# Transformer block: forget-gated attention, windowed pooling, product-key gated feed-forward layer

A Trainium2 kernel in raw Bass, and a series of changes to it. Each change is traced through the code, then its result is given.

The kernel walks one `stages` list: a first normalisation, 25 weight projections with attention heads, pooling and sums of squares placed inside and between them, a second normalisation and the early up-projections. Retrieval rounds, stored up-projections and a streamed down-projection follow in hardware loops. Every weight of the 25 projections and the up-projections is loaded by the Sync queue into `raw`, split into a high part by the Scalar engine and a low part by the Pool engine, and used by the Tensor engine as three matmuls in `three`. Up to the early up-projections, banks 0 and 1 hold projections, bank 2 sums of squares and pool mixes, bank 3 the attention products, and banks 4 to 7 scores, transposes and values. All ordering between engines comes from explicit semaphore counts, and the Vector engine orders many of its own steps through `dve_done`.

## The inputs

The reference program's inputs, by name, type and shape:

~~~text
x: float32 [1, 512, 1024]
norm1_g: float32 [1, 1024]
w_in: float32 [1, 1024, 2056]
b_forget: float32 [1, 8]
q_norm_g: float32 [1, 8, 64]
k_norm_g: float32 [1, 8, 64]
w_pool: float32 [1, 4, 128, 128]
pool_scale: float32 [1, 512]
w_out: float32 [1, 1024, 1024]
norm2_g: float32 [1, 1024]
w_query: float32 [1, 1024, 2048]
peer_sub_keys: float32 [1, 2, 128, 128]
expert_u: float32 [1, 16384, 1024]
expert_v: float32 [1, 16384, 1024]
~~~

## The kernel

This version passes the check below. Parts that the changes do not touch are left out, as marked.

~~~python
import concourse.bass as bass
from concourse import mybir
from contextlib import ExitStack
F32 = mybir.dt.float32
F32R = mybir.dt.float32r
U32 = mybir.dt.uint32
ALU = mybir.AluOpType
ACT = mybir.ActivationFunctionType
AX = mybir.AxisListType
P = 128
T = 512
D = 1024
KD = D // P
TB = T // P
HEADS, DH = 8, 64
WINDOWS = (2, 4, 8, 16)
PH = 8
TOPK = 16
NKEY = 128
NCH = 128
PAD = 16
EPS = 1e-6
LOWEST = -3.0e38
VALUES = (0, 1, 5, 6)
F_W = 2
QK_W = (3, 4) + tuple(range(7, 13))
POOL_W, OUT_W, EARLY_W = 13, 17, 25
UP_EARLY = 4
QUERY_W = EARLY_W + UP_EARLY
RAW, SPLIT = 2, 2
ROUND_Q, ROUND_U = 4, 8
ROUND_W = ROUND_Q + ROUND_U
ROUNDS = 2 * PH // ROUND_Q
UP_RETR = ROUNDS * ROUND_U
SOFT_TURNS = (1, 1, 1)
UP_SOFT = 2 * sum(SOFT_TURNS)
UP_GATE = 16
UP_REST = 6
STORED = UP_EARLY + UP_RETR + UP_SOFT + UP_GATE + UP_REST
SOFT_W = QUERY_W + ROUNDS * ROUND_W
GATE_W = SOFT_W + UP_SOFT
REST_W = GATE_W + UP_GATE
EXP_W = REST_W + UP_REST
U_LAG = SOFT_W - (UP_EARLY + UP_RETR)
BODIES = NCH - STORED >> 1
GROUP = 4
GROUPS = T // GROUP // UP_GATE
GATE_TURNS = UP_GATE // TB // 2
PIECES = 4
PIECE = NCH // PIECES
C_ID, C_MASK, C_IOTA, C_BLOCK, C_ONES, C_CNT, C_EPS = 0, 128, 256, 384, 512, 640, 704
N_CONST = 705
G1, G2, QG, KG, PS, BF = 0, 8, 16, 20, 24, 28
N_VEC = 29
def program(nc, xT, wst, vecs, consts, w_pool, keysT, uT, v, out):
    g_dram = nc.dram_tensor("gates_dram", (NCH, P, T), F32, kind="Internal").ap()
    a_dram = nc.dram_tensor("a_dram", (STORED, P, T), F32, kind="Internal").ap()
    f_dram = nc.dram_tensor("forget_dram", (HEADS, T), F32, kind="Internal").ap()
    ctx = ExitStack()
    with ctx:
        def sb(name, shape, dt=F32, where=ctx):
            return where.enter_context(nc.sbuf_tensor(name, shape, dt))
        def sem(name):
            return ctx.enter_context(nc.semaphore(name))
        cst = sb("cst", [P, N_CONST])
        vec = sb("vec", [P, N_VEC])
        x = sb("x", [P, KD, T])
        hh = sb("hh", [P, KD, T], F32R)
        hl = sb("hl", [P, KD, T], F32R)
        raw = sb("raw", [P, RAW, D])
        wh = sb("wh", [P, SPLIT, D], F32R)
        wl = sb("wl", [P, SPLIT, D], F32R)
        act_a = sb("act_a", [P, 2, T])
        norms = ExitStack()
# ... lines 75 to 77 left out
        norms.close()
        slotT = sb("slotT", [P, 3, T])
        mixers = ExitStack()
        mh = sb("mh", [P, KD, T], F32R, mixers)
        ml = sb("ml", [P, KD, T], F32R, mixers)
        qn = sb("qn", [P, 4, T], where=mixers)
        kn = sb("kn", [P, 4, T], where=mixers)
        vs = sb("vs", [P, TB, T], where=mixers)
        pr = sb("pr", [P, 2, TB, T], where=mixers)
        pT = sb("pT", [P, 2, 1280], where=mixers)
        nf = sb("nf", [P, 2, T], where=mixers)
        zc = sb("zc", [P, 2, T], where=mixers)
        sq = sb("sq", [P, 2, T], where=mixers)
        pad = sb("pad", [P, 3, PAD + T], where=mixers)
        pm = sb("pm", [P, T], where=mixers)
        newt = sb("newt", [P, T], where=mixers)
        fg = sb("fg", [HEADS, 3, T], where=mixers)
        rmax = sb("rmax", [P, 2, TB], where=mixers)
        nmax = sb("nmax", [P, 2, TB], where=mixers)
        rsum = sb("rsum", [P, 2, TB], where=mixers)
        rrec = sb("rrec", [P, 2, TB], where=mixers)
        wp = sb("wp", [P, 4, P], where=mixers)
        mixers.close()
        retr = ExitStack()
        keys = sb("keys", [P, 2, NKEY], where=retr)
        qh = sb("qh", [P, 2, T], where=retr)
        sc = sb("sc", [P, 4, TB, NKEY], where=retr)
        sc2 = sb("sc2", [P, TB, NKEY], where=retr)
        kv = sb("kv", [P, 2, TB, TOPK], where=retr)
        ku = sb("ku", [P, 2, TB, TOPK], U32, where=retr)
# ... lines 108 to 138 left out
        bank = [ctx.enter_context(nc.psum_tensor(f"bank{i}", [P, T], F32)) for i in range(8)]
        GP = 2
        SS, PV = 2, 3
        S_BANK, PT_BANK = 4, 6
        ident = cst[:, C_ID:C_ID + P]
        iota = cst[:, C_IOTA:C_IOTA + P]
        block_ones = cst[:, C_BLOCK:C_BLOCK + P]
        ones = cst[:, C_ONES:C_ONES + P]
        mask = cst[:, C_MASK:C_MASK + P]
        in_consts, in_pool, in_keys = sem("in_consts"), sem("in_pool"), sem("in_keys")
        in_x = [sem(f"in_x{i}") for i in range(4)]
        raw_in = [sem(f"raw_in{i}") for i in range(RAW)]
        w_hi, w_lo, w_used = sem("w_hi"), sem("w_lo"), sem("w_used")
        sq_ready, sq_used = sem("sq_ready"), sem("sq_used")
        var_ready, ln_ready, root_ready = sem("var_ready"), sem("ln_ready"), sem("root_ready")
        h_ready, h_hi, h_lo = sem("h_ready"), sem("h_hi"), sem("h_lo")
        g_ready, g_hi, g_lo = sem("g_ready"), sem("g_hi"), sem("g_lo")
        early_scaled, early_done = sem("early_scaled"), sem("early_done")
        zc_ready, zc_used, v_saved = sem("zc_ready"), sem("zc_used"), sem("v_saved")
        f_taken, f_abs, f_ln, f_done, f_stored = (sem("f_taken"), sem("f_abs"), sem("f_ln"), sem("f_done"),
                                                  sem("f_stored"))
        nf_in = [sem("nf_in0"), sem("nf_in1")]
        s_ready, s_masked, e_ready, p_scaled = sem("s_ready"), sem("s_masked"), sem("e_ready"), sem("p_scaled")
        pt_ready, pt_saved, pv_ready = sem("pt_ready"), sem("pt_saved"), sem("pv_ready")
        att_hi, att_lo = sem("att_hi"), sem("att_lo")
        pool_prod, pool_hi, pool_lo, x1_ready = sem("pool_prod"), sem("pool_hi"), sem("pool_lo"), sem("x1_ready")
        out_done = sem("out_done")
        sc_prod, sc_ready, sc_used = sem("sc_prod"), sem("sc_ready"), sem("sc_used")
        gd_ready, ge_ready, sel_ready = sem("gd_ready"), sem("ge_ready"), sem("sel_ready")
        tr_ready, tr_saved = sem("tr_ready"), sem("tr_saved")
        oh_ready, oh_used, gp_used = sem("oh_ready"), sem("oh_used"), sem("gp_used")
        gp_stored = [sem("gp_stored0"), sem("gp_stored1")]
        a_out = [sem("a_out0"), sem("a_out1")]
        at_in = [sem("at_in0"), sem("at_in1")]
        w_ready, v_hi, v_lo = sem("w_ready"), sem("v_hi"), sem("v_lo")
        y_ready, y_added = sem("y_ready"), sem("y_added")
        vraw_in = [sem("vraw_in0"), sem("vraw_in1")]
        gt_in = [sem("gt_in0"), sem("gt_in1")]
        dve_done = sem("dve_done")
        stored = sem("stored")
        FREE_BANKS, FREE_SC, FREE_OH, FREE_A, FREE_V, FREE_W, FREE_Y, FREE_SUM = 2, 4, 2, 16, 2, 2, 2 * KD, KD
        def score(h, at=(0, 0, 3, 5)):
            return [(k, "score", (h, b)) for b, k in enumerate(at)] + [(5, "scale", h)]
        def head(h, n, *more):
            inner = score(h + 1) + [(1, "transpose", (h, 2))] + list(more)
            return [("transpose", (h, 0), []), ("transpose", (h, 1), []),
                    ("proj", n, sorted(inner, key=lambda item: item[0]))]
        stages = [("norm1", 0, [])] + [("proj", n, []) for n in (*VALUES[:2], F_W, *QK_W[:2])]
        stages += [("proj", VALUES[2], []), ("ss", 0, []), ("proj", VALUES[3], []), ("ss", 1, [])]
        stages += [("proj", QK_W[2], []), ("proj", QK_W[3], score(0))]
        stages += head(0, QK_W[4], (6, "ss", 2)) + [("proj", QK_W[5], [(1, "ss", 3)]), ("pv", 0, [])]
        stages += head(1, QK_W[6], (6, "ss", 4)) + [("pv", 1, [])]
        stages += head(2, QK_W[7], (6, "ss", 5)) + [("pv", 2, [])]
        stages += head(3, POOL_W, (6, "ss", 6)) + [("pv", 3, [])]
        stages += head(4, POOL_W + 1, (6, "ss", 7), (7, "mean", 0)) + [("pv", 4, [])]
        stages += head(5, POOL_W + 2, (6, "mean", 1), (6, "poolmix", 0)) + [("pv", 5, [])]
        stages += head(6, POOL_W + 3, (6, "mean", 2), (6, "poolmix", 1)) + [("pv", 6, [])]
        stages += [("transpose", (7, g), []) for g in range(3)] + [("pv", 7, [])]
        stages += [("mean", 3, []), ("poolmix", 2, []), ("poolmix", 3, [])]
        stages += [("proj", OUT_W + m, []) for m in range(KD)] + [("norm2", 0, []), ("early", 0, [])]
        in_turn = [s for what, i, inner in stages for s in [(w, j) for _, w, j in inner] + [(what, i)]]
        SCORED = [n for n in range(QUERY_W) for what, i, inner in stages
                  if (what, i) == ("proj", n) and any(w == "scale" for _, w, _ in inner)]
        def kind(n):
            return ("f" if n == F_W else "v" if n in VALUES else "qk" if n in QK_W else "pool" if n < OUT_W
                    else "out")
        def z_of(n):
            return QK_W.index(n) if n in QK_W else n - POOL_W + len(QK_W)
        def bank_of(n):
            return n % 2
        def taken(n):
            return {"f": (f_taken, 1), "out": (x1_ready, n - OUT_W + 1)}.get(kind(n)) or (zc_ready, z_of(n) + 1)
        SQ_QK, SQ_OUT = KD, 2 * KD
        PT_AT = ((0, 512), (512, 384), (896, 384))
        KEY_AT = (0, 512, 896, 1152)
        block = ctx.enter_context(nc.Block())
        @block.sync
        def _(sp):
# ... lines 217 to 221 left out
            for n in range(QUERY_W):
# ... lines 223 to 233 left out
                if n >= RAW:
                    sp.wait_ge(w_lo, n - RAW + 1)
                sp.dma_start(raw[:, n % RAW, :], wst[n] if n < EARLY_W else uT[n - EARLY_W])\
                  .then_inc(raw_in[n % RAW], 16)
            def load_w(n, static, src):
                sp.wait_ge(w_lo, n - (RAW - 1))
                sp.dma_start(raw[:, static % RAW, :], src.rearrange("a p n -> p (a n)"))\
                  .then_inc(raw_in[static % RAW], 16)
# ... lines 242 to 247 left out
            def load_u(n, static, row):
                load_w(n, static, uT[bass.ds(row, 1)])
# ... lines 250 to 271 left out
            def load_down(it, g, j):
                c, q = it * 2 + (g * STORED + j), it * 4 + (2 * g + j)
                sp.wait_ge(v_lo, q + 1)
                sp.dma_start(vraw[:, j, :], v[bass.ds(c, 1)].rearrange("a p n -> p (a n)")).then_inc(vraw_in[j], 16)
                sp.wait_ge(w_ready, q + 1)
                sp.dma_start(gt[:, j, :], g_dram[bass.ds(c, 1)].rearrange("a p n -> p (a n)")).then_inc(gt_in[j], 16)
                if g == 0:
                    sp.dma_start(old_a[:, j, :], a_dram[bass.ds(c, 1)].rearrange("a p n -> p (a n)"))\
                      .then_inc(at_in[j], 16)
            def body(it, last=False):
                load_down(it, 0, 0)
                load_down(it, 0, 1)
                if not last:
                    for j in range(2):
                        load_w(it * 2 + (EXP_W + 2 + j), EXP_W + j, uT[bass.ds(it * 2 + (STORED + 2 + j), 1)])
                load_down(it, 1, 0)
                load_down(it, 1, 1)
# ... lines 289 to 295 left out
        def _(pool):
            def split_lo(n, slot_raw, slot):
                pool.wait_ge(w_hi, n + 1)
                pool.tensor_tensor(wl[:, slot, :], raw[:, slot_raw, :], wh[:, slot, :].bitcast(F32), ALU.subtract)\
                    .then_inc(w_lo, 1)
            def split_v(it, g, j):
                s = 2 * g + j
                pool.wait_ge(v_hi, it * 4 + (s + 1))
                pool.tensor_tensor(vl[:, s, :], vraw[:, j, :], vh[:, s, :].bitcast(F32), ALU.subtract)\
                    .then_inc(v_lo, 1)
            for n in range(QUERY_W):
                split_lo(n, n % RAW, n % SPLIT)
            with pool.Fori(0, ROUNDS) as it:
                for k in range(ROUND_W):
                    split_lo(it * ROUND_W + (QUERY_W + k), (QUERY_W + k) % RAW, (QUERY_W + k) % SPLIT)
            with pool.Fori(0, (EXP_W - SOFT_W) // 2) as it:
                for j in range(2):
                    split_lo(it * 2 + (SOFT_W + j), (SOFT_W + j) % RAW, (SOFT_W + j) % SPLIT)
            for j in range(2):
                split_lo(EXP_W + j, (EXP_W + j) % RAW, (EXP_W + j) % SPLIT)
            pool.sem_inc(v_lo, FREE_V)
            def body(it, last=False):
                for g in range(2):
                    for j in range(2):
                        split_v(it, g, j)
                    if g == 0 and not last:
                        for j in range(2):
                            split_lo(it * 2 + (EXP_W + 2 + j), (EXP_W + j) % RAW, (EXP_W + j) % SPLIT)
            with pool.Fori(0, BODIES - 1) as it:
                body(it)
            body(BODIES - 1, last=True)
        @block.scalar
        def _(act):
            def split_hi(n, static, round_):
                act.wait_ge(raw_in[static % RAW], round_ * 16)
                if static >= SPLIT:
                    act.wait_ge(w_used, n - (SPLIT - 1))
                act.activation(wh[:, static % SPLIT, :], raw[:, static % RAW, :], ACT.Copy).then_inc(w_hi, 1)
            def square(i, src):
                if i >= 2:
                    act.wait_ge(sq_used, i - 1)
                act.activation(sq[:, i % 2, :], src, ACT.Square).then_inc(sq_ready, 1)
            roots = 0
            for what, i in in_turn:
                if what == "norm1":
                    for k in range(KD):
                        act.wait_ge(in_x[k // 2], 16)
                        square(k, x[:, k, :])
                elif what == "proj":
                    n = i
                    split_hi(n + 2, n + 2, (n + 2) // RAW + 1)
# ... lines 347 to 353 left out
                    elif kind(n) in ("qk", "pool"):
# ... lines 355 to 358 left out
                        elif z == 0:
                            act.wait_ge(h_lo, KD)
                        act.activation(zc[:, z % 2, :], bank[bank_of(n)][:, :], ACT.Copy).then_inc(zc_ready, 1)
                        if kind(n) == "qk":
                            act.wait_ge(zc_ready, z + 1)
                            square(SQ_QK + z, zc[:, z % 2, :])
                    elif kind(n) == "out":
                        m = n - OUT_W
                        act.wait_ge(x1_ready, m + 1)
                        square(SQ_OUT + m, x[:, m, :])
                        act.wait_ge(g_ready, m + 1)
                        act.activation(mh[:, m, :], zc[:, m % 2, :], ACT.Copy).then_inc(g_hi, 1)
                elif what == "poolmix":
                    act.wait_ge(pool_prod, i + 1)
                    act.wait_ge(in_consts, 32)
                    act.activation(hh[:, i, :], bank[SS][:, :], ACT.Copy, scale=vec[:, PS + i:PS + i + 1])\
                       .then_inc(pool_hi, 1)
                elif what == "score":
                    h, b = i
                    act.wait_ge(s_masked, TB * h + b + 1)
# ... lines 379 to 381 left out
                elif what == "transpose":
                    h, g = i
                    at, size = PT_AT[g]
                    act.wait_ge(pt_ready, 3 * h + g + 1)
                    if h >= 2:
                        act.wait_ge(pv_ready, h - 1)
                    act.activation(pT[:, h % 2, at:at + size], bank[PT_BANK + (3 * h + g) % 2][:, 0:size],
                                   ACT.Copy).then_inc(pt_saved, 1)
                elif what == "pv":
                    rows = slice(DH * (i % 2), DH * (i % 2) + DH)
                    act.wait_ge(pv_ready, i + 1)
                    act.activation(hh[rows, 4 + i // 2, :], bank[PV][rows, :], ACT.Copy).then_inc(att_hi, 1)
                if what in ("norm1", "ss", "norm2"):
                    act.wait_ge(var_ready, roots + 1)
                    act.activation(root[:, :], var[:, :], ACT.Ln).then_inc(ln_ready, 1)
                    act.wait_ge(ln_ready, roots + 1)
                    act.activation(root[:, :], root[:, :], ACT.Exp, scale=-0.5).then_inc(root_ready, 1)
                    roots += 1
                if what in ("norm1", "norm2"):
                    base, dst = (0, mh) if what == "norm1" else (KD, hh)
                    for k in range(KD):
                        if what == "norm1" and k in (0, 2):
                            split_hi(k // 2, k // 2, 1)
                        act.wait_ge(h_ready, base + k + 1)
                        if what == "norm2" and k == 0:
                            act.wait_ge(w_used, EARLY_W)
                        if what == "norm2" and k in (0, 4):
                            n = EARLY_W + 2 + k // 4
                            split_hi(n, n, n // RAW + 1)
                        act.activation(dst[:, k, :], zc[:, k % 2, :], ACT.Copy).then_inc(h_hi, 1)
                if what == "early":
                    act.sem_inc(out_done, FREE_BANKS)
# ... lines 414 to 416 left out
                    for i in range(UP_EARLY):
# ... lines 418 to 424 left out
                        act.dma_start(a_dram[i], act_a[:, i % 2, :]).then_inc(a_out[i % 2], 16)
                    act.dma_start(keys[:, :, :], keysT).then_inc(in_keys, 16)
            def next_hi(n, static, rounds):
                split_hi(n + 2, static + 2, rounds + ((static + 2) // RAW + 1))
            def gelu(n, static, slot):
                act.wait_ge(w_used, n + 1)
                act.activation(act_a[:, slot, :], bank[static % 2][:, :], ACT.Gelu).then_inc(out_done, 1)
            def up_stored(n, static, rounds, turn, j):
                act.wait_ge(a_out[j], turn * 16 + FREE_A)
                gelu(n, static, j)
                next_hi(n, static, rounds)
                act.wait_ge(out_done, n + (FREE_BANKS + 1 - QUERY_W))
                act.dma_start(a_dram[bass.ds(turn * 2 + j, 1)].rearrange("a p n -> p (a n)"), act_a[:, j, :])\
                   .then_inc(a_out[j], 16)
# ... lines 439 to 451 left out
            def ups_stored(first, turns):
                with act.Fori(0, turns) as it:
                    for j in range(2):
                        up_stored(it * 2 + (first + j), first + j, it, it + (first - U_LAG) // 2, j)
# ... lines 456 to 480 left out
            def split_v(it, g, j):
                s = 2 * g + j
                act.wait_ge(vraw_in[j], it * 32 + 16 * (g + 1))
                act.wait_ge(y_ready, it * 16 + KD * (g + 1))
                act.activation(vh[:, s, :], vraw[:, j, :], ACT.Copy).then_inc(v_hi, 1)
            def body(it, last=False):
                split_v(it, 0, 0)
                split_v(it, 0, 1)
                for j in range(2):
                    act.wait_ge(w_ready, it * 4 + (j + 1))
                    gelu(it * 2 + (EXP_W + j), EXP_W + j, j)
                    if not last:
                        next_hi(it * 2 + (EXP_W + j), EXP_W + j, it)
                split_v(it, 1, 0)
                split_v(it, 1, 1)
            with act.Fori(0, BODIES - 1) as it:
                body(it)
            body(BODIES - 1, last=True)
        @block.tensor
        def _(pe):
            def three(dst, ah, al, bh, bl, start, stop):
                pe.matmul(dst, ah, bh, start=start, stop=False)
                pe.matmul(dst, ah, bl, start=False, stop=False)
                return pe.matmul(dst, al, bh, start=False, stop=stop)
            def project(dst, s, right_h, right_l, between=None):
                for k in range(KD):
                    if between is not None:
                        between(k)
                    last = three(dst, wh[:, s, k * P:(k + 1) * P], wl[:, s, k * P:(k + 1) * P],
                                 right_h[:, k, :], right_l[:, k, :], k == 0, k == KD - 1)
                last.then_inc(w_used, 1)
            def sum_square(i, weights, start, stop):
                pe.wait_ge(sq_ready, i + 1)
                pe.matmul(bank[SS][:, :], weights, sq[:, i % 2, :], start=start, stop=stop).then_inc(sq_used, 1)
            pe.wait_ge(in_consts, 32)
            last_in_bank = {}
            def run(what, i, inner):
                if what == "norm1":
                    for k in range(KD):
                        sum_square(k, ones, k == 0, k == KD - 1)
                elif what == "proj":
                    n, kd = i, kind(i)
                    pe.wait_ge(w_lo, n + 1)
                    if kd == "v":
                        pair = VALUES.index(n)
                        pe.wait_ge(h_lo, 2 * pair + 2)
                        for b in range(TB):
                            for kk in range(2):
                                k = 2 * pair + kk
                                at, w = slice(b * P, (b + 1) * P), slice(kk * T, (kk + 1) * T)
                                last = three(bank[S_BANK + b][:, :], mh[:, k, at], ml[:, k, at],
                                             wh[:, n % SPLIT, w], wl[:, n % SPLIT, w], k == 0, k == KD - 1)
                        last.then_inc(w_used, 1)
                        return
                    if bank_of(n) in last_in_bank:
                        pe.wait_ge(*taken(last_in_bank[bank_of(n)]))
                    last_in_bank[bank_of(n)] = n
                    if n == F_W:
                        pe.wait_ge(h_lo, KD)
                    def between(k):
                        if n == OUT_W and k < 4:
                            pe.wait_ge(pool_lo, k + 1)
                        elif n == OUT_W:
                            pe.wait_ge(att_lo, 2 * (k - 4) + 2)
                        for at, w, j in inner:
                            if at == k:
                                run(w, j, [])
                    project(bank[bank_of(n)][:, :], n % SPLIT, *((hh, hl) if kd == "out" else (mh, ml)), between)
                    if n > OUT_W:
                        sum_square(SQ_OUT + n - OUT_W - 1, ones, n == OUT_W + 1, False)
                elif what == "ss":
                    pe.wait_ge(var_ready, 1 + i)
                    sum_square(SQ_QK + i, block_ones, True, True)
                elif what == "poolmix":
                    pe.wait_ge(zc_used, 9 + i)
                    if i:
                        pe.wait_ge(pool_lo, i)
                    else:
                        pe.wait_ge(var_ready, 9)
                        pe.wait_ge(in_pool, 16)
                    pe.matmul(bank[SS][:, :], wp[:, i, :], pm[:, :], start=True, stop=True).then_inc(pool_prod, 1)
                elif what == "score":
                    h, b = i
                    c, m = h // 2, TB * h + b
                    rows = slice(DH * (h % 2), DH * (h % 2) + DH)
                    pe.wait_ge(zc_used, 2 * c + 2)
                    if m >= 2:
                        pe.wait_ge(s_masked, m - 1)
                    else:
                        pe.wait_ge(v_saved, TB)
                    pe.matmul(bank[S_BANK + m % 2][:, 0:(b + 1) * P], qn[rows, c, b * P:(b + 1) * P],
                              kn[rows, c, 0:(b + 1) * P], start=True, stop=True).then_inc(s_ready, 1)
                elif what == "transpose":
# ... lines 574 to 577 left out
                    if m >= 2:
                        pe.wait_ge(pt_saved, m - 1)
                    for at, (key, b) in enumerate(pieces):
                        last = pe.transpose(bank[PT_BANK + m % 2][:, at * P:(at + 1) * P],
                                            pr[:, h % 2, b, key * P:(key + 1) * P], ident)
                    last.then_inc(pt_ready, 1)
                elif what == "pv":
                    h = i
                    pe.wait_ge(pt_saved, 3 * h + 3)
# ... lines 587 to 592 left out
                                         start=(key == 0), stop=(key == TB - 1))
                    last.then_inc(pv_ready, 1)
                elif what == "norm2":
                    sum_square(SQ_OUT + KD - 1, ones, False, True)
                elif what == "early":
                    for j in range(UP_EARLY):
                        pe.wait_ge(w_lo, EARLY_W + j + 1)
                        project(bank[S_BANK + j][:, :], (EARLY_W + j) % SPLIT, mh, ml,
                                (lambda k: pe.wait_ge(g_lo, k + 1)) if j == 0 else None)
            for stage in stages:
                run(*stage)
            pe.wait_ge(h_lo, 2 * KD)
            pe.wait_ge(in_keys, 16)
            def turn(n, static, between=None):
                pe.wait_ge(w_lo, n + 1)
                pe.wait_ge(out_done, n + (1 - QUERY_W))
                project(bank[static % 2][:, :], static % SPLIT, hh, hl, between)
            def scores(it, k):
                pe.wait_ge(early_done, UP_EARLY)
                pe.wait_ge(out_done, it * ROUND_W + (FREE_BANKS + 3 * k + 1))
                pe.wait_ge(sc_ready, it * ROUND_Q + (k + 1))
                for b in range(TB):
                    last = pe.matmul(bank[S_BANK + k % 2][:, b * P:(b + 1) * P], qh[:, k % 2, b * P:(b + 1) * P],
                                     keys[:, k % 2, :], start=True, stop=True)
                last.then_inc(sc_prod, 1)
            with pe.Fori(0, ROUNDS) as it:
                for k in range(ROUND_Q):
                    for j in range(3):
                        n = QUERY_W + 3 * k + j
                        turn(it * ROUND_W + n, n)
                    scores(it, k)
            def turns(first, count):
                with pe.Fori(0, count) as it:
                    for j in range(2):
                        turn(it * 2 + (first + j), first + j)
# ... lines 628 to 640 left out
                    def frames(k):
                        group = it * (2 * GROUPS) + (GROUPS * j + k)
                        pe.wait_ge(oh_ready, group + 1)
                        pe.wait_ge(gp_used, group + 1)
                        for t in range(GROUP):
                            last = pe.matmul(bank[GP + k % 2][:, t * P:(t + 1) * P], ohb[:, k % 2, t, :],
                                             oha[:, k % 2, t, :], start=True, stop=True)
                        last.then_inc(oh_used, 1)
# ... lines 649 to 651 left out
            def down(it, g):
                pe.wait_ge(w_ready, it * 4 + (FREE_W + 2 * g + 2))
                pe.wait_ge(v_lo, it * 4 + (FREE_V + 2 * g + 2))
                for m in range(KD):
                    pe.wait_ge(y_added, it * 16 + (KD * g + m - 3 + FREE_SUM))
                    for j in range(2):
                        s, at_ = 2 * g + j, slice(m * P, (m + 1) * P)
                        last = three(bank[4 + m % 4][:, :], vh[:, s, at_], vl[:, s, at_], Wh[:, s, :], Wl[:, s, :],
                                     j == 0, j == 1)
                    last.then_inc(y_ready, 1)
# ... lines 662 to 667 left out
        def _(dve):
            base, count = 0, 0
            def lo_part(i, k, hi_done, lo_done, high, low):
                dve.wait_ge(hi_done, i + 1)
                dve.tensor_tensor(low[:, k, :], zc[:, k % 2, :], high[:, k, :].bitcast(F32), ALU.subtract)\
                   .then_inc(lo_done, 1)
            def step(instruction):
                nonlocal count
                count += 1
                instruction.then_inc(dve_done, 1)
            def fence():
                dve.wait_ge(dve_done, base + count)
            def fence_apart():
                dve.drain()
            for i in range(3):
                step(dve.memset(pad[:, i, 0:PAD], 0.0))
            dve.wait_ge(in_consts, 32)
            for i in range(4):
                dve.wait_ge(in_x[i], 16)
            roots = 0
            for what, i in in_turn:
                if what in ("norm1", "ss", "norm2"):
                    scale, eps = {"norm1": (1.0 / D, EPS), "norm2": (1.0 / D, EPS),
                                  "ss": (1.0, DH * EPS) if i % 2 == 0 else (1.0 / DH, EPS)}[what]
                    dve.wait_ge(sq_used, {"norm1": KD, "ss": SQ_QK + i + 1, "norm2": 3 * KD}[what])
                    fence()
                    dve.tensor_scalar(var[:, :], bank[SS][:, :], scale, eps, ALU.mult, ALU.add).then_inc(var_ready, 1)
                    dve.wait_ge(root_ready, roots + 1)
                    roots += 1
                    step(dve.scalar_tensor_tensor(newt[:, :], root[:, :], -0.5, root[:, :], ALU.mult, ALU.mult))
                    fence()
                    step(dve.tensor_tensor(newt[:, :], newt[:, :], var[:, :], ALU.mult))
                    fence()
                    step(dve.scalar_tensor_tensor(rinv[:, :], newt[:, :], 1.5, root[:, :], ALU.add, ALU.mult))
                    fence()
                if what == "ss":
                    n, c = i, i // 2
                    dst, g = (qn, QG) if i % 2 == 0 else (kn, KG)
                    dve.scalar_tensor_tensor(dst[:, c, :], zc[:, n % 2, :], vec[:, g + c:g + c + 1], rinv[:, :],
                                             ALU.mult, ALU.mult).then_inc(zc_used, 1)
                    dve.wait_ge(zc_used, i + 1)
                elif what in ("norm1", "norm2"):
                    first, g, high, low = (0, G1, mh, ml) if what == "norm1" else (KD, G2, hh, hl)
                    for k in range(KD):
                        if k >= 2:
                            dve.wait_ge(h_lo, first + k - 1)
                        elif first:
                            dve.wait_ge(g_lo, KD)
# ... lines 716 to 720 left out
                elif what == "early":
                    for i in range(UP_EARLY):
                        dve.wait_ge(w_used, EARLY_W + i + 1)
                        dve.tensor_tensor(bank[S_BANK + i][:, :], bank[S_BANK + i][:, :], rinv[:, :], ALU.mult)\
                           .then_inc(early_scaled, 1)
                elif what == "proj":
                    n, kd = i, kind(i)
                    if kd == "f":
                        dve.wait_ge(w_used, F_W + 1)
                        dve.tensor_scalar(fg[:, 0, :], bank[bank_of(n)][0:HEADS, :], vec[0:HEADS, BF:BF + 1], None,
                                          ALU.add).then_inc(f_taken, 1)
                        dve.wait_ge(f_taken, 1)
# ... lines 733 to 737 left out
                        fence()
                        step(dve.tensor_scalar(fg[:, 0, :], fg[:, 0, :], -1.0, None, ALU.mult))
                        fence()
                        dve.tensor_tensor_scan(fg[:, 2, :], fg[:, 0, :], fg[:, 1, :], 0.0, ALU.add, ALU.bypass)\
                           .then_inc(f_done, 1)
                    elif n == VALUES[-1]:
                        dve.wait_ge(w_used, n + 1)
                        for b in range(TB):
                            dve.tensor_copy(vs[:, b, :], bank[S_BANK + b][:, :]).then_inc(v_saved, 1)
                    elif kd == "out":
                        m = n - OUT_W
                        dve.wait_ge(w_used, n + 1)
                        dve.tensor_tensor(x[:, m, :], x[:, m, :], bank[bank_of(n)][:, :], ALU.add)\
                           .then_inc(x1_ready, 1)
                        if m == 0:
# ... lines 753 to 755 left out
                        dve.wait_ge(x1_ready, m + 1)
                        dve.tensor_scalar(zc[:, m % 2, :], x[:, m, :], vec[:, G2 + m:G2 + m + 1], None, ALU.mult)\
                           .then_inc(g_ready, 1)
                        lo_part(m, m, g_hi, g_lo, mh, ml)
                elif what == "mean":
                    g, z = i, len(QK_W) + i
                    w = WINDOWS[g]
                    dve.wait_ge(zc_ready, z + 1)
# ... lines 764 to 766 left out
                    while s < w:
                        fence()
                        dst = 2 if src == 1 else 1
                        step(dve.tensor_tensor(pad[:, dst, PAD:], pad[:, src, PAD:],
                                               pad[:, src, PAD - s:PAD + T - s], ALU.add))
                        src, s = dst, 2 * s
                    fence()
                    if g:
# ... lines 775 to 781 left out
                    dve.tensor_tensor(pm[:, 0:PAD], pm[:, 0:PAD], zc[:, z % 2, 0:PAD], ALU.subtract)\
                       .then_inc(zc_used, 1)
                elif what == "poolmix":
                    dve.wait_ge(pool_hi, i + 1)
                    dve.scalar_tensor_tensor(hl[:, i, :], bank[SS][:, :], vec[:, PS + i:PS + i + 1],
                                             hh[:, i, :].bitcast(F32), ALU.mult, ALU.subtract).then_inc(pool_lo, 1)
                elif what == "score":
                    h, b = i
                    s = bank[S_BANK + (TB * h + b) % 2]
# ... lines 791 to 800 left out
                    fence()
                    dve.tensor_scalar(nmax[:, h % 2, b:b + 1], rmax[:, h % 2, b:b + 1], -1.0, None, ALU.mult)\
                       .then_inc(s_masked, 1)
                elif what == "scale":
                    h = i
                    dve.wait_ge(e_ready, TB * (h + 1))
                    step(dve.reciprocal(rrec[:, h % 2, :], rsum[:, h % 2, :]))
                    fence()
                    for b in range(TB):
                        size = (b + 1) * P
                        dve.tensor_scalar(pr[:, h % 2, b, 0:size], pr[:, h % 2, b, 0:size], rrec[:, h % 2, b:b + 1],
                                          None, ALU.mult).then_inc(p_scaled, 1)
                elif what == "pv":
                    rows = slice(DH * (i % 2), DH * (i % 2) + DH)
                    dve.wait_ge(att_hi, i + 1)
                    dve.tensor_tensor(hl[rows, 4 + i // 2, :], bank[PV][rows, :],
                                      hh[rows, 4 + i // 2, :].bitcast(F32), ALU.subtract).then_inc(att_lo, 1)
            dve.sem_inc(sc_used, FREE_SC)
            fence()
            before = count
            with dve.Fori(0, ROUNDS) as it:
                base, count = it * RETRIEVE_STEPS + before, 0
                for k in range(4):
# ... lines 824 to 840 left out
                    for b in range(TB):
                        ins = dve.max_index(ku_[:, b, 8:16], kt[:, b, 8:16], sc2[:, b, :])
                        if b < TB - 1:
                            step(ins)
                        else:
                            ins.then_inc(sc_used, 1)
                    if half == 0:
# ... lines 848 to 869 left out
                    step(dve.tensor_copy(best[:, :, bass.ds(h, 1), :].rearrange("p b a k -> p b (a k)"), tv[:, :, :]))
                    step(dve.tensor_scalar(ab[:, 0], pos[:, :, :], 4, None, ALU.logical_shift_right))
                    step(dve.tensor_scalar(ab[:, 1], pos[:, :, :], 15, None, ALU.bitwise_and))
                    fence()
# ... lines 874 to 936 left out
            def add_up(it, g):
                for m in range(KD):
                    dve.wait_ge(y_ready, it * 16 + (FREE_Y + KD * g + m + 1))
                    dve.wait_ge(y_added, it * 16 + (KD * g + m + 1))
                    dve.tensor_tensor(x[:, m, :], x[:, m, :], bank[4 + m % 4][:, :], ALU.add).then_inc(y_added, 1)
# ... lines 942 to 947 left out
RETRIEVE_STEPS = 2 * (2 * (4 + 8 + 4 + 3) + 2 + 4 + 8 + 4 + 4 + 3 + 1 + 2 + 2 + 2)
_OUT = "out_dram"
def _constants(np):
    c = np.zeros((P, N_CONST), np.float32)
    p = np.arange(P)
    c[:, C_ID:C_ID + P] = np.eye(P)
    c[:, C_MASK:C_MASK + P] = np.where(p[None, :] <= p[:, None], 0.0, -1.0e30)
    c[:, C_IOTA:C_IOTA + P] = p[None, :]
    c[:, C_BLOCK:C_BLOCK + P] = p[:, None] // DH == p[None, :] // DH
    c[:, C_ONES:C_ONES + P] = 1.0
    for g, w in enumerate(WINDOWS):
        c[:, C_CNT + PAD * g:C_CNT + PAD * (g + 1)] = 1.0 / np.minimum(np.arange(PAD) + 1, w)
    c[:, C_EPS] = 1.0
    return c
def kernel(x, norm1_g, w_in, b_forget, q_norm_g, k_norm_g, w_pool, pool_scale, w_out,
# ... lines 963 to 969 left out
    def column_chunks(w):
        n = w.shape[1] // P
        return w.reshape(KD, P, n, P).transpose(2, 1, 0, 3).reshape(n, P, KD * P)
# ... lines 973 to 995 left out
    aps = [nc.dram_tensor(n, v.shape, mybir.dt.from_np(v.dtype), kind="ExternalInput").ap() for n, v in ins.items()]
    aps.append(nc.dram_tensor(_OUT, (P, KD, T), F32, kind="ExternalOutput").ap())
# ... lines 998 to 1001 left out
~~~

## The check

Each version is built for the chip and then run in the instruction-level simulator with its race detector on. The run must end, and the outputs must be finite and agree with the reference within bounds. A version can fail by a data race (a PSUM bank conflict among them), a semaphore race, a deadlock, NaN or inf, wrong values, a read of memory that it has not written, or a refusal by the build. The simulator fills memory that was never written with NaN and refuses most reads of bytes that still belong to an earlier tile.

## Change 1, to the kernel above

~~~diff
--- before.py
+++ after.py
@@ -178,23 +178,25 @@
         stored = sem("stored")
         FREE_BANKS, FREE_SC, FREE_OH, FREE_A, FREE_V, FREE_W, FREE_Y, FREE_SUM = 2, 4, 2, 16, 2, 2, 2 * KD, KD
         def score(h, at=(0, 0, 3, 5)):
-            return [(k, "score", (h, b)) for b, k in enumerate(at)] + [(5, "scale", h)]
+            return [(k, "score", (h, b)) for b, k in enumerate(at)] + [(6, "scale", h)]
         def head(h, n, *more):
-            inner = score(h + 1) + [(1, "transpose", (h, 2))] + list(more)
+            inner = list(more) + score(h + 1) + [(1, "transpose", (h, 2))]
             return [("transpose", (h, 0), []), ("transpose", (h, 1), []),
                     ("proj", n, sorted(inner, key=lambda item: item[0]))]
-        stages = [("norm1", 0, [])] + [("proj", n, []) for n in (*VALUES[:2], F_W, *QK_W[:2])]
-        stages += [("proj", VALUES[2], []), ("ss", 0, []), ("proj", VALUES[3], []), ("ss", 1, [])]
-        stages += [("proj", QK_W[2], []), ("proj", QK_W[3], score(0))]
-        stages += head(0, QK_W[4], (6, "ss", 2)) + [("proj", QK_W[5], [(1, "ss", 3)]), ("pv", 0, [])]
-        stages += head(1, QK_W[6], (6, "ss", 4)) + [("pv", 1, [])]
-        stages += head(2, QK_W[7], (6, "ss", 5)) + [("pv", 2, [])]
-        stages += head(3, POOL_W, (6, "ss", 6)) + [("pv", 3, [])]
-        stages += head(4, POOL_W + 1, (6, "ss", 7), (7, "mean", 0)) + [("pv", 4, [])]
+        def sums(i):
+            return [(0, "ss", i), (1, "norm", i)]
+        stages = [("norm1", 0, [])] + [("proj", n, []) for n in (*VALUES[:2], F_W, QK_W[0])]
+        stages += [("proj", QK_W[1], [(4, "ss", 0)]), ("norm", 0, []), ("proj", VALUES[2], []), ("ss", 1, [])]
+        stages += [("norm", 1, []), ("proj", VALUES[3], []), ("proj", QK_W[2], []), ("proj", QK_W[3], score(0))]
+        stages += head(0, QK_W[4], *sums(2)) + [("proj", QK_W[5], sums(3)), ("pv", 0, [])]
+        stages += head(1, QK_W[6], *sums(4)) + [("pv", 1, [])]
+        stages += head(2, QK_W[7], *sums(5)) + [("pv", 2, [])]
+        stages += head(3, POOL_W, *sums(6)) + [("pv", 3, [])]
+        stages += head(4, POOL_W + 1, *sums(7), (7, "mean", 0)) + [("pv", 4, [])]
         stages += head(5, POOL_W + 2, (6, "mean", 1), (6, "poolmix", 0)) + [("pv", 5, [])]
         stages += head(6, POOL_W + 3, (6, "mean", 2), (6, "poolmix", 1)) + [("pv", 6, [])]
-        stages += [("transpose", (7, g), []) for g in range(3)] + [("pv", 7, [])]
-        stages += [("mean", 3, []), ("poolmix", 2, []), ("poolmix", 3, [])]
+        stages += [("poolmix", 2, []), ("transpose", (7, 0), []), ("transpose", (7, 1), []), ("mean", 3, [])]
+        stages += [("transpose", (7, 2), []), ("pv", 7, []), ("poolmix", 3, [])]
         stages += [("proj", OUT_W + m, []) for m in range(KD)] + [("norm2", 0, []), ("early", 0, [])]
         in_turn = [s for what, i, inner in stages for s in [(w, j) for _, w, j in inner] + [(what, i)]]
         SCORED = [n for n in range(QUERY_W) for what, i, inner in stages
@@ -502,12 +504,12 @@
                 pe.matmul(dst, ah, bh, start=start, stop=False)
                 pe.matmul(dst, ah, bl, start=False, stop=False)
                 return pe.matmul(dst, al, bh, start=False, stop=stop)
-            def project(dst, s, right_h, right_l, between=None):
-                for k in range(KD):
+            def project(dst, s, right_h, right_l, between=None, order=range(KD)):
+                for k in order:
                     if between is not None:
                         between(k)
                     last = three(dst, wh[:, s, k * P:(k + 1) * P], wl[:, s, k * P:(k + 1) * P],
-                                 right_h[:, k, :], right_l[:, k, :], k == 0, k == KD - 1)
+                                 right_h[:, k, :], right_l[:, k, :], k == order[0], k == order[-1])
                 last.then_inc(w_used, 1)
             def sum_square(i, weights, start, stop):
                 pe.wait_ge(sq_ready, i + 1)
@@ -545,7 +547,8 @@
                         for at, w, j in inner:
                             if at == k:
                                 run(w, j, [])
-                    project(bank[bank_of(n)][:, :], n % SPLIT, *((hh, hl) if kd == "out" else (mh, ml)), between)
+                    project(bank[bank_of(n)][:, :], n % SPLIT, *((hh, hl) if kd == "out" else (mh, ml)), between,
+                            (4, 5, 6, 0, 1, 2, 3, 7) if n == OUT_W else range(KD))
                     if n > OUT_W:
                         sum_square(SQ_OUT + n - OUT_W - 1, ones, n == OUT_W + 1, False)
                 elif what == "ss":
@@ -602,12 +605,12 @@
             for stage in stages:
                 run(*stage)
             pe.wait_ge(h_lo, 2 * KD)
-            pe.wait_ge(in_keys, 16)
             def turn(n, static, between=None):
                 pe.wait_ge(w_lo, n + 1)
                 pe.wait_ge(out_done, n + (1 - QUERY_W))
                 project(bank[static % 2][:, :], static % SPLIT, hh, hl, between)
             def scores(it, k):
+                pe.wait_ge(in_keys, 16)
                 pe.wait_ge(early_done, UP_EARLY)
                 pe.wait_ge(out_done, it * ROUND_W + (FREE_BANKS + 3 * k + 1))
                 pe.wait_ge(sc_ready, it * ROUND_Q + (k + 1))
@@ -692,6 +695,7 @@
                     dve.wait_ge(sq_used, {"norm1": KD, "ss": SQ_QK + i + 1, "norm2": 3 * KD}[what])
                     fence()
                     dve.tensor_scalar(var[:, :], bank[SS][:, :], scale, eps, ALU.mult, ALU.add).then_inc(var_ready, 1)
+                if what in ("norm1", "norm", "norm2"):
                     dve.wait_ge(root_ready, roots + 1)
                     roots += 1
                     step(dve.scalar_tensor_tensor(newt[:, :], root[:, :], -0.5, root[:, :], ALU.mult, ALU.mult))
@@ -700,7 +704,7 @@
                     fence()
                     step(dve.scalar_tensor_tensor(rinv[:, :], newt[:, :], 1.5, root[:, :], ALU.add, ALU.mult))
                     fence()
-                if what == "ss":
+                if what == "norm":
                     n, c = i, i // 2
                     dst, g = (qn, QG) if i % 2 == 0 else (kn, KG)
                     dve.scalar_tensor_tensor(dst[:, c, :], zc[:, n % 2, :], vec[:, g + c:g + c + 1], rinv[:, :],
~~~

The change splits each "ss" stage into a sum and a later "norm", reschedules both with the closing poolmix, mean and transpose stages, gives OUT_W's `project` its own k order, and moves the `in_keys` wait into `scores`. Two things are to be checked: whether `bank[SS]`, `var` and `root` keep each sum until its consumer has read it, and whether every engine's waits can be met in the new stage order.

On the Tensor engine "ss" i runs `pe.wait_ge(var_ready, 1 + i)` before its matmul into `bank[SS]`. The Vector engine raises `var_ready` when it has read that bank, once for "norm1" and once per "ss", so sum i waits for the read of sum i-1. Poolmix 0 waits for 9. In the new list norm i stands before ss i+1; it waits for `root_ready`, raised by the Exp that follows the Ln of `var`, and its `fence()` closes the steps reading `var` and `root`. No sum is overwritten early.

The Scalar engine meets ss 0 before it splits weight 6, but QK_W[1]'s weight 4 was split in the F_W stage, so the matmul at k = 4 can run. Square 8+z needs `sq_used` 7+z, which is ss z-2; ss 2 sits at k = 0 of QK_W[4], ahead of square 12. Scores of heads 2, 4 and 6 need `zc_used` 4, 6 and 8, all raised in earlier stages. Poolmix 3 needs 12: eight norms and four means. OUT_W opens at k = 4 and closes at 7. Every wait has its source.

Verdict: it passes the check.

Result: the version passed the check.

## Change 2, on top of change 1

~~~diff
--- before.py
+++ after.py
@@ -547,8 +547,7 @@
                         for at, w, j in inner:
                             if at == k:
                                 run(w, j, [])
-                    project(bank[bank_of(n)][:, :], n % SPLIT, *((hh, hl) if kd == "out" else (mh, ml)), between,
-                            (4, 5, 6, 0, 1, 2, 3, 7) if n == OUT_W else range(KD))
+                    project(bank[bank_of(n)][:, :], n % SPLIT, *((hh, hl) if kd == "out" else (mh, ml)), between)
                     if n > OUT_W:
                         sum_square(SQ_OUT + n - OUT_W - 1, ones, n == OUT_W + 1, False)
                 elif what == "ss":
~~~

The change drops the explicit k order from the OUT_W call of `project`, so that projection walks k from 0 to 7 like the others. Two things are to be checked: whether the `pool_lo` and `att_lo` waits in `between` are all met by stages placed ahead of OUT_W, and whether the `start` and `stop` flags fall on the first and last matmuls issued into the bank.

For `n == OUT_W`, `between` asks for `pool_lo` k + 1 when k is below 4 and for `att_lo` 2 * (k - 4) + 2 above. The Vector engine raises `pool_lo` once per poolmix stage and `att_lo` once per pv stage. The list places poolmix 0 and 1 inside head(5) and head(6), pv 0 to 6 after earlier projections, and then poolmix 2, pv 7 and poolmix 3, all before OUT_W. That gives 4 and 8, the most that k = 3 and k = 7 ask for. Poolmix 3's matmul is issued before the projection is entered, so `pool_prod` 4, `pool_hi` 4 and `pool_lo` 4 need nothing from OUT_W.

`project` now uses `order=range(KD)`, so `order[0]` is 0 and `order[-1]` is 7. `start` falls on the first of 24 matmuls and `stop` on the last. They go to bank 1, and the OUT_W stage has an empty `inner`, so no other group enters between them. The Trainium skill, "PSUM — Partial Sum Buffer", says the first flag clears the bank's written bits and later matmuls add. The sum is complete.

Verdict: it passes the check.

Result: the version passed the check.

## Change 3, on top of change 1

~~~diff
--- before.py
+++ after.py
@@ -704,7 +704,7 @@
                     fence()
                     step(dve.scalar_tensor_tensor(rinv[:, :], newt[:, :], 1.5, root[:, :], ALU.add, ALU.mult))
                     fence()
-                if what == "norm":
+                if what == "ss":
                     n, c = i, i // 2
                     dst, g = (qn, QG) if i % 2 == 0 else (kn, KG)
                     dve.scalar_tensor_tensor(dst[:, c, :], zc[:, n % 2, :], vec[:, g + c:g + c + 1], rinv[:, :],
~~~

The change makes the Vector engine write `qn` or `kn` from `zc` and `rinv` in the "ss" stage, while the steps that compute `rinv` stay in "norm". Two things are to be checked: whether `rinv` holds the scale of sum i when the `scalar_tensor_tensor` reads it, and whether `zc_used` is raised only once `zc` and the finished `qn` or `kn` may be handed on.

At "ss" i the Vector engine writes `var`, passes over the block under `if what in ("norm1", "norm", "norm2"):`, and comes to the product with `rinv`. The printed step that writes `rinv[:, :]` stands in that block, which for sum i is entered only at norm i, later in the list. So ss 0 reads the `rinv` left by "norm1", a scale over all 1024 features, and every later ss i reads the one of norm i-1. Even sums use `(1.0, DH * EPS)` and odd ones `(1.0 / DH, EPS)`, so from i = 1 on each `kn` takes a query's scale and each later `qn` a key's. None of the eight products has its own scale.

`zc` is complete at the product: its square follows `zc_ready`, and `sq_used` SQ_QK + i + 1 has been awaited. `zc_used` rises when the product is done, and `dve.wait_ge(zc_used, i + 1)` keeps the next write of `rinv` behind the read. The hand-over is therefore ordered, but `score` asks for `zc_used` 2 * c + 2, which says nothing of the scale, and multiplies `qn` and `kn` with foreign scales. The attention output is wrong.

Verdict: it gives wrong values.

Result: the version gave wrong values.

~~~text
output 0 (1, 512, 1024): relative error 4.382e-01 (under 2e-2 is asked for); farthest at (0, 314, 852): 53.78368377685547 for 9.486721992492676
~~~

## Change 4, on top of change 1

~~~diff
--- before.py
+++ after.py
@@ -695,7 +695,6 @@
                     dve.wait_ge(sq_used, {"norm1": KD, "ss": SQ_QK + i + 1, "norm2": 3 * KD}[what])
                     fence()
                     dve.tensor_scalar(var[:, :], bank[SS][:, :], scale, eps, ALU.mult, ALU.add).then_inc(var_ready, 1)
-                if what in ("norm1", "norm", "norm2"):
                     dve.wait_ge(root_ready, roots + 1)
                     roots += 1
                     step(dve.scalar_tensor_tensor(newt[:, :], root[:, :], -0.5, root[:, :], ALU.mult, ALU.mult))
~~~

The change removes the separate condition on the `root_ready` wait and the steps that produce `rinv`, so they run in "ss" while the product into `qn` or `kn` stays in "norm". Two things are to be checked: whether `rinv` still holds sum i's value when "norm" reads it, and whether the `root_ready` wait in "ss" can be met by the Scalar engine in its own stage order.

With the condition gone, the `root_ready` wait and the three steps belong to `if what in ("norm1", "ss", "norm2"):`. At ss i the last step writes `rinv` and a `fence()` follows, so the value is complete when the stage ends. The block is next entered at ss i+1, and the list puts norm i before it: ss 0, the QK_W[1] projection, norm 0; ss 1, norm 1; ss 2, two scores, norm 2; and likewise up to 7. The product in "norm" therefore reads sum i's `rinv`, and it, not "ss", raises `zc_used`.

At ss i the Vector engine waits for `root_ready` i + 2. The Scalar engine walks the same `in_turn`, and its branch for "ss" waits for `var_ready` i + 2, raised by the `tensor_scalar` just before the new wait. Ln, Exp and the increment need nothing later from the Vector engine. That `tensor_scalar` needs `sq_used` 9 + i, from a Tensor matmul that waits for `var_ready` 1 + i and a square made in an earlier projection stage. For ss 0, weight 4 was already split in the F_W stage. No circle closes.

Verdict: it passes the check.

Result: the version passed the check.

## Change 5, on top of change 1

~~~diff
--- before.py
+++ after.py
@@ -610,7 +610,6 @@
                 pe.wait_ge(out_done, n + (1 - QUERY_W))
                 project(bank[static % 2][:, :], static % SPLIT, hh, hl, between)
             def scores(it, k):
-                pe.wait_ge(in_keys, 16)
                 pe.wait_ge(early_done, UP_EARLY)
                 pe.wait_ge(out_done, it * ROUND_W + (FREE_BANKS + 3 * k + 1))
                 pe.wait_ge(sc_ready, it * ROUND_Q + (k + 1))
~~~

The change deletes the wait on `in_keys` at the head of `scores`, leaving the waits on `early_done`, `out_done` and `sc_ready`. Two things are to be checked: whether the remaining waits still protect `qh` and the bank that `scores` writes, and whether some other wait orders the DMA into `keys` before the matmuls that read it.

`scores` writes `bank[S_BANK + k % 2]`, banks 4 and 5, which the early projections also filled; `early_done` at `UP_EARLY` asks for all four of those. `out_done` asks for 12 * it + 2 + 3 * k + 1, and `sc_ready` for 4 * it + k + 1, one more for each use of a `qh` slot. These lines are untouched, so `qh` and the banks keep the guards they had.

The other operand is `keys[:, k % 2, :]`. The Scalar engine fills it with `act.dma_start(keys[:, :, :], keysT).then_inc(in_keys, 16)` at the end of "early". Between the stage loop and the first score matmul the Tensor engine's waits name `h_lo`, `w_lo`, `out_done`, `early_done` and `sc_ready`. Scalar increments that follow the DMA in program order show only that it was issued. The Trainium skill, "DMA: Bandwidth & Descriptors", states that only the full 16 on the DMA's own semaphore means that all data landed. At it = 0, k = 0 the matmul reads `keys` with none of that count awaited, while the 128 KiB can still be in flight: a data race on `keys`.

Verdict: it fails with a data race.

Result: the version failed with a data race.

~~~text
RaceCondition: Single-core race (core 0)
READ(keys) without proper synchronization with prior op WRITE(keys) that updates in_keys to 16, but this READ only waited on in_keys >= 0. The prior op is SDMA packets on HWDGE queue of Activation (qActDynamicHW) engines 0,1,2,3,4,5,6,7,8,9,10,11,12,13,14,15 (#4 on engine 0).
Prior Instruction I-1351 : ACT DMACopy out=[dt.float32@keys_set:[[256, 128], [1, 256]]] in=[dt.float32@keysT_dram_set:[[256, 128], [1, 256]]] queue=qActDynamicHW mode=Copy oob_is_err=True cce_op=AluOpType.bypass single_packet=False ant_dge_precooked=True  update:S[in_keys]+=16
[cut]
~~~

## Change 6, to the kernel above

~~~diff
--- before.py
+++ after.py
@@ -502,12 +502,12 @@
                 pe.matmul(dst, ah, bh, start=start, stop=False)
                 pe.matmul(dst, ah, bl, start=False, stop=False)
                 return pe.matmul(dst, al, bh, start=False, stop=stop)
-            def project(dst, s, right_h, right_l, between=None):
-                for k in range(KD):
+            def project(dst, s, right_h, right_l, between=None, order=range(KD)):
+                for k in order:
                     if between is not None:
                         between(k)
                     last = three(dst, wh[:, s, k * P:(k + 1) * P], wl[:, s, k * P:(k + 1) * P],
-                                 right_h[:, k, :], right_l[:, k, :], k == 0, k == KD - 1)
+                                 right_h[:, k, :], right_l[:, k, :], k == order[0], k == order[-1])
                 last.then_inc(w_used, 1)
             def sum_square(i, weights, start, stop):
                 pe.wait_ge(sq_ready, i + 1)
@@ -545,7 +545,8 @@
                         for at, w, j in inner:
                             if at == k:
                                 run(w, j, [])
-                    project(bank[bank_of(n)][:, :], n % SPLIT, *((hh, hl) if kd == "out" else (mh, ml)), between)
+                    project(bank[bank_of(n)][:, :], n % SPLIT, *((hh, hl) if kd == "out" else (mh, ml)), between,
+                            (4, 5, 6, 0, 1, 2, 3, 7) if n == OUT_W else range(KD))
                     if n > OUT_W:
                         sum_square(SQ_OUT + n - OUT_W - 1, ones, n == OUT_W + 1, False)
                 elif what == "ss":
@@ -602,12 +603,12 @@
             for stage in stages:
                 run(*stage)
             pe.wait_ge(h_lo, 2 * KD)
-            pe.wait_ge(in_keys, 16)
             def turn(n, static, between=None):
                 pe.wait_ge(w_lo, n + 1)
                 pe.wait_ge(out_done, n + (1 - QUERY_W))
                 project(bank[static % 2][:, :], static % SPLIT, hh, hl, between)
             def scores(it, k):
+                pe.wait_ge(in_keys, 16)
                 pe.wait_ge(early_done, UP_EARLY)
                 pe.wait_ge(out_done, it * ROUND_W + (FREE_BANKS + 3 * k + 1))
                 pe.wait_ge(sc_ready, it * ROUND_Q + (k + 1))
@@ -692,6 +693,7 @@
                     dve.wait_ge(sq_used, {"norm1": KD, "ss": SQ_QK + i + 1, "norm2": 3 * KD}[what])
                     fence()
                     dve.tensor_scalar(var[:, :], bank[SS][:, :], scale, eps, ALU.mult, ALU.add).then_inc(var_ready, 1)
+                if what in ("norm1", "norm", "norm2"):
                     dve.wait_ge(root_ready, roots + 1)
                     roots += 1
                     step(dve.scalar_tensor_tensor(newt[:, :], root[:, :], -0.5, root[:, :], ALU.mult, ALU.mult))
~~~

The change gives OUT_W's `project` its own k order, moves the `in_keys` wait into `scores`, and runs the steps that produce `rinv` only for "norm1", "norm" and "norm2". Two things are to be checked: whether OUT_W's accumulation opens and closes correctly with its `pool_lo` and `att_lo` waits met, and whether `rinv` holds each "ss" stage's own scale when `qn` or `kn` is written.

OUT_W walks k as 4, 5, 6, 0, 1, 2, 3, 7; `k == order[0]` opens the group at 4 and `k == order[-1]` closes it at 7. Its waits reach `pool_lo` 4 and `att_lo` 8, and the four poolmix and eight pv stages all stand earlier in the list. That place holds.

`stages` here holds "ss" entries and no "norm", so the Vector engine skips `dve.wait_ge(root_ready, roots + 1)` for all eight sums. At ss 0 it writes `var` and raises `var_ready` to 2, on which the Scalar engine starts the Ln that reads `var`. The Vector engine goes on to ss 1. Its `w_used` 7 rests on weight 6 and its `sq_used` 10 on square 9, both made by the Scalar engine in the QK_W[1] stage, ahead of that Ln; `fence()` counts only Vector steps. Nothing orders ss 1's write of `var` after the Ln's read, which is a data race.

A second fault is that `rinv` keeps the value of "norm1" for every `qn` and `kn`. Values are compared only after the run, so the race is met first.

Verdict: it fails with a data race.

Result: the version failed with a data race.

~~~text
RaceCondition: Single-core race (core 0)
WRITE(var) without proper synchronization with prior op READ(var) which is Activation instruction #33, but this WRITE is only synchronized with Activation instructions through #31.
Prior Instruction I-960 : ACT Activation wait:S[var_ready]>=2 out=[dt.float32@root_set:[[512, 128], [1, 512]]] in=[dt.float32@var_set:[[512, 128], [1, 512]], 0, 1, 0] func=ActivationFunctionType.Ln  update:S[ln_ready]++1
[cut]
~~~
